# A change to a kernel

A Trainium2 kernel in raw Bass. Each change is traced through the code before it is run; then its result is given, and at the end why.

## The inputs

From the reference program:

~~~python
D_MODEL = 1024
BATCH = 1
SEQ = 512
DEPTH = 1
CTX_LEN = 256
GRID_W = 64
D_MIX = D_MODEL
RW_WIDTH = D_MIX // 2
RW_HEAD = 64
RW_HEADS = RW_WIDTH // RW_HEAD
DECAY_LORA = 64
AAA_LORA = 64
MLA_WIDTH = D_MIX - RW_WIDTH
MLA_HEADS = 8
QK_NOPE = 64
QK_ROPE = 32
QK_DIM = QK_NOPE + QK_ROPE
V_HEAD = MLA_WIDTH // MLA_HEADS
Q_LORA = 384
KV_LORA = 256
AXIS_DIM = QK_ROPE // 2
ROPE_THETA = 10000.0
Q_BLOCK = 128
NORM_EPS = 1e-6
LNX_EPS = 64e-5
ATTN_SCALE = QK_DIM ** -0.5
N_SHIFT = 3 * RW_WIDTH + 2 * DECAY_LORA + 2 * AAA_LORA
MLA_LAT = Q_LORA + KV_LORA + QK_ROPE
D_IN = N_SHIFT + RW_WIDTH + MLA_LAT + MLA_WIDTH
SPLITS = (N_SHIFT, N_SHIFT + RW_WIDTH, N_SHIFT + RW_WIDTH + MLA_LAT)
DEPTH_2 = 4
N_MIXERS = 3
HEAD_DIM = 64
MIX_WIDTH = D_MODEL
A_HEADS = 16
A_KV_HEADS = 4
A_GROUP = A_HEADS // A_KV_HEADS
A_IN = A_HEADS * HEAD_DIM + 2 * A_KV_HEADS * HEAD_DIM + MIX_WIDTH
B_HEADS = MIX_WIDTH // HEAD_DIM
WIN_H = 8
WIN_W = 16
C_HEADS = MIX_WIDTH // (2 * HEAD_DIM)
def setup_inputs(seed=0):
    out = dict(first_inputs(seed))
    for name, value in second_inputs(seed + 1).items():
        if name != "x":
            out[name + "_2"] = value
    return out
def setup_inputs(seed=0):
    import zlib
    import numpy as np
    out = dict(_drawn_inputs(seed))
    spreads = {}
    factors = {'ada_b': 3.98,
     'norm_g': 3.642,
     'rw_w2': 8.0,
     'rw_a0': 8.0,
     'rw_kk': 7.687,
     'rw_ka': 8.0,
     'rw_lnx_g': 8.0,
     'rw_lnx_b': 8.0,
     'mla_q_norm_g': 8.0,
     'mla_kv_norm_g': 8.0,
     'mla_w_uq': 4.961,
     'norm_g_2': 8.0,
     'ada_b_2': 7.901,
     'a_q_g_2': 8.0,
     'a_k_g_2': 8.0,
     'b_q_g_2': 8.0,
     'b_k_g_2': 8.0,
     'b_rpb_2': 8.0,
     'c_q_g_2': 8.0,
     'c_k_g_2': 8.0,
     'c_lam_q1_2': 64.0,
     'c_lam_k1_2': 64.0,
     'c_lam_q2_2': 7.788,
     'c_lam_k2_2': 22.007,
     'c_subln_g_2': 8.0}
    for name, (base, spread) in spreads.items():
        noise = np.random.default_rng([zlib.crc32(name.encode()), seed]).standard_normal(out[name].shape)
        drawn = base * np.exp(spread * noise) if base else spread * noise
        out[name] = jnp.asarray(drawn.astype(out[name].dtype))
    for name, factor in factors.items():
        out[name] = (out[name] * factor).astype(out[name].dtype)
    return out
~~~

## The kernel

This version passes the check below. Parts that the changes do not touch are left out, as marked.

~~~python
import math
from dataclasses import dataclass
from contextlib import ExitStack, contextmanager
import numpy as np
import concourse.bass as bass
from concourse import mybir
F32 = mybir.dt.float32
ALU = mybir.AluOpType
ACT = mybir.ActivationFunctionType
AX = mybir.AxisListType.X
P = 128
D = 1024
KT = D // P
SEQ, CTX = 512, 256
XT, CT = SEQ // P, CTX // P
NT = XT + CT
TOK = SEQ + CTX
# ... lines 18 to 20 left out
RW = 512
HEAD = 64
PAIRS = RW // P
CH = 64
XC, CC = SEQ // CH, CTX // CH
NC = XC + CC
N_SHIFT = 3 * RW + 256
SHIFT_TILES = N_SHIFT // P
# ... lines 29 to 33 left out
GAP = SEQ + 2
US = GAP + CTX
MLA_COL = N_SHIFT + RW
GM_COL = MLA_COL + Q_LORA + KV_LORA + QK_ROPE
PARAMS = [("c", 8), ("c_ctx", 8), ("c_2", 8), ("c_ctx_2", 8), ("ada_b", 24), ("norm_g", 8),
          ("ada_b_2", 96), ("norm_g_2", 32), ("mu_prev", 14), ("mu_next", 14), ("w0", 8), ("a0", 8),
# ... lines 40 to 47 left out
def shape_masks():
    s, t = np.meshgrid(np.arange(CH), np.arange(CH), indexing="ij")
# ... lines 50 to 53 left out
    rows = np.stack([out[n] for n in MASKS], 1).astype(np.float32)
    return np.concatenate([rows, rows], 0)
def shape_resets():
    r = np.ones((2, US), np.float32)
# ... lines 58 to 61 left out
    return np.broadcast_to(r[None], (P, 2, US)).copy()
def shape_rope(axis):
    n = axis // 2
    inv = (10000.0 ** (-np.arange(0, axis, 2, dtype=np.float32) / np.float32(axis))).astype(np.float32)
    tok = np.arange(SEQ)
    row, col = (tok // GRID).astype(np.float32), (tok % GRID).astype(np.float32)
    c = np.ones((TOK, 2, 2, n), np.float32)
    s = np.zeros((TOK, 2, 2, n), np.float32)
    for g, pos in enumerate((row, col)):
        ang = (pos[:, None] * inv).astype(np.float32)
        c[:SEQ, g, 0] = c[:SEQ, g, 1] = np.cos(ang)
        s[:SEQ, g, 0] = -np.sin(ang)
        s[:SEQ, g, 1] = np.sin(ang)
    both = np.stack([c, s]).reshape(2, NT, P, 4 * n)
    return np.ascontiguousarray(both.transpose(2, 0, 1, 3))
def shape_window():
    col, key = np.arange(P) % QCOLS, np.arange(KCOLS)[None]
    starts = [np.maximum(col - 8, 0), col, np.minimum(col + 8, 16)]
    m = np.stack([np.where((key >= a[:, None]) & (key < a[:, None] + 16), 0.0, -1e30) for a in starts], 1)
    late = np.stack([col >= 8, col < 8], 1)
    return np.ascontiguousarray(np.concatenate([m.reshape(P, 3 * KCOLS), late], 1).astype(np.float32))
def col_of(c):
    return c * CH if c < XC else GAP + (c - XC) * CH
# ... lines 85 to 89 left out
QCOLS, KCOLS, SPAN = 16, 32, 48
# ... lines 91 to 96 left out
    def tick(self, n=1):
        self.count += n
        return self.sem, n
    def now(self):
        return self.sem, self.count
    def at(self, n):
        return self.sem, self.base + n
class Weights:
    SLOTS = 2
    def __init__(self, prog):
        self.prog = prog
        self.slots = [prog.keep(f"weights{i}", [P, KT * WCOLS]) for i in range(self.SLOTS)]
        self.loaded = [prog.counter(f"weights_loaded{i}") for i in range(self.SLOTS)]
        self.through = []
# ... lines 111 to 116 left out
    def send(self, sync, used=None):
        until = min((self.next if used is None else used) + self.SLOTS, len(self.chunks))
        while self.sent < until:
            n = self.sent
            src, rows, width = self.chunks[n]
# ... lines 122 to 125 left out
            sync.dma_start(dst, src).then_inc(self.loaded[n % self.SLOTS].sem, 16)
            self.sent += 1
    def send_next(self, sync):
        src, rows, width = self.chunks[self.sent]
# ... lines 130 to 132 left out
        sync.dma_start(dst, src).then_inc(self.loaded[self.sent % self.SLOTS].sem, 16)
        self.sent += 1
    def get(self, eng, again=None):
# ... lines 136 to 139 left out
        eng.wait_ge(self.loaded[n % self.SLOTS].sem, 16 * (n // self.SLOTS + 1))
# ... lines 141 to 143 left out
class Program:
# ... lines 145 to 148 left out
        self.psum = self.stack.enter_context(nc.psum_tensor("psum", [P, 8 * 512], F32))
        self.stages = 0
    def keep(self, name, shape):
        return self.stack.enter_context(self.nc.sbuf_tensor(name, shape, F32))
    def counter(self, name):
        if name not in self.counters:
            self.counters[name] = Counter(self.stack.enter_context(self.nc.semaphore(name)))
        return self.counters[name]
    def bank(self, i, n=1):
        return self.psum[:, 512 * i:512 * (i + n)]
# ... lines 159 to 190 left out
def init_stage(pr):
# ... lines 192 to 196 left out
    c_v = a["ctx"].rearrange("(t p) n -> p t n", p=P)
    with pr.stage() as (block, local):
# ... lines 199 to 213 left out
        def _(dve):
# ... lines 215 to 224 left out
            m, n, r = PCOL["mu_prev"], PCOL["mu_next"], SHIFT_TILES
            link(dve.tensor_tensor(pr.mu_self[:, :], pr.par[:, m:m + r], pr.par[:, n:n + r], ALU.add))
            link(dve.tensor_scalar(pr.mu_self[:, :], pr.mu_self[:, :], -1.0, 1.0, ALU.mult, ALU.add))
            w = PCOL["w0"]
# ... lines 229 to 251 left out
def mod_operands(pr, dve, silu_w, pick, block, step, chunks=1):
# ... lines 253 to 259 left out
    at = 2 * (chunks - 1 - c)
# ... lines 261 to 276 left out
def begin_stage(pr, out_t, bias_col, g_col):
# ... lines 278 to 282 left out
    with pr.stage() as (block, local):
# ... lines 284 to 335 left out
        def _(act):
# ... lines 337 to 362 left out
            for h in range(2):
# ... lines 364 to 367 left out
                for f in (4 * h + 2, 4 * h + 3):
                    for v, cols in enumerate((slice(0, SEQ), slice(SEQ, TOK))):
# ... lines 370 to 374 left out
        def _(pool):
            pool.memset(power[:, :], -0.5).then_inc(*chained.tick())
            for i in range(NT):
                c = slice(i, i + 1)
# ... lines 379 to 383 left out
        def _(dve):
# ... lines 385 to 398 left out
            for h in range(2):
                fs, gs = slice(4 * h, 4 * h + 4), slice(8 + 4 * h, 12 + 4 * h)
# ... lines 401 to 418 left out
                for f in (4 * h, 4 * h + 1, 4 * h + 2):
                    for v, cols in enumerate((slice(0, SEQ), slice(SEQ, TOK))):
# ... lines 421 to 433 left out
def layer_in_stage(pr, layer, kind, ctx_out, q_t, k_t, v_s, z_s, follow=None):
# ... lines 435 to 468 left out
    with pr.stage() as (block, local):
# ... lines 470 to 473 left out
        at = 2 * WCOLS + (2 * NT * 64 if rope else 2 * 64)
# ... lines 475 to 605 left out
        def _(act):
            zs = 0
            def move(j):
# ... lines 609 to 615 left out
                src = pr.bank(j % 2)[:, :].rearrange("p (b t) -> p b t", b=4)
                if kind == "B" and ck == "k" and t < XT:
                    dst = k_t[:, 4 * part:4 * part + 4, 0:SEQ].rearrange("p b (r c) -> p b r c", c=GRID)
                    dst = dst[:, :, :, QCOLS * t:QCOLS * t + QCOLS]
                    src = src.rearrange("p b (r c) -> p b r c", c=QCOLS)
                act.activation(dst, src, ACT.Copy).then_inc(*moved.tick())
# ... lines 622 to 626 left out
            def read_unit(i):
# ... lines 628 to 641 left out
                else:
# ... lines 643 to 645 left out
                    act.activation(tanh_z[:, zs % 2, :], ps(i)[:, :], ACT.Tanh, scale=0.5).then_inc(*z_read.tick())
# ... lines 647 to 674 left out
        def _(pool):
# ... lines 676 to 712 left out
            def right_sums(c, piece):
                w = pr.weights.get(pool, w_next + c)
                ks = slice(2 * (piece // 4), 2 * (piece // 4) + 2)
                hs = slice(KH + 2 * (piece // 4), KH + 2 * (piece // 4) + 2)
# ... lines 717 to 737 left out
            for g in range(len(pairs) + 1):
                both = [i for i in (2 * g - 2, 2 * g - 1) if i in turn_no]
                if both:
                    mean_of(both[0])
# ... lines 742 to 744 left out
                if rope:
                    for i in both:
# ... lines 747 to 929 left out
def bring_back(pr, sync):
    src = pr.x_aside.ap().rearrange("p (t n) -> p t n", t=NT)
    sync.dma_start(pr.X[:, :, :], src).then_inc(*pr.counter("x_back").tick(16))
# ... lines 933 to 944 left out
def pair_attention(pr, local, pairs, next_mod, spare=None, entry=None):
    (scored, maxed, exped, filled, taken_a, taken_v, summed, scaled, mixed, finished, operands) = (
        pr.counter(s) for s in (
            "at_scored", "at_maxed", "at_exped", "at_turned", "at_moved_a", "at_moved_v", "at_chained", "at_weighted",
            "at_mixed", "at_stored", "mod_operands"))
# ... lines 950 to 983 left out
    def blocks_of(i):
        if joined(i):
            return [(m, CTX * t + P * kt) for m in range(2) for kt in range(2) for t in range(2)]
# ... lines 987 to 1001 left out
    def tensor(pe, part):
# ... lines 1003 to 1005 left out
        def score(i, m, a, b):
            unit = units[i]
            if joined(i):
                tile = unit["tiles"][a // CTX]
                return pe.matmul(score_at(i, m)[:, a:b], tile["q"][m], tile["k"][m], start=True, stop=True)
            return pe.matmul(score_at(i, m)[:, a:b], unit["q"][m], unit["k"][m][:, a:b], start=True, stop=True)
        def score_pair(p):
            c, d = 2 * p, 2 * p + 1
            if joined(c):
                for i in (c, d):
                    if p:
                        wait_taken(p - 1, i - c if joined(2 * p - 1) else 2 * (i - c))
                    for a in range(0, SEQ, CTX):
                        for m in (1, 0):
                            last = score(i, m, a, a + CTX)
# ... lines 1021 to 1096 left out
        def do_mix(i):
# ... lines 1098 to 1103 left out
            if joined(i):
                for kt in range(2):
                    for m in range(2):
                        x = turned_at(i, m, P * kt)
                        last = pe.matmul(OUT[64 * m:64 * m + 64, unit["at"]:unit["at"] + CTX], unit["tiles"][0]["v"][m][kt],
# ... lines 1109 to 1154 left out
    def scalar(act, part):
        def do_exp(i, m):
# ... lines 1157 to 1159 left out
            if joined(i):
                for t in range(2):
                    cols, x = slice(CTX * t, CTX * t + CTX), 2 * m + t
# ... lines 1163 to 1169 left out
        def take_step(p, e):
# ... lines 1171 to 1173 left out
            dst, src = step_out(0, e)
            act.activation(dst, src, ACT.Copy).then_inc(*taken_a.tick())
# ... lines 1176 to 1204 left out
    def vector(dve, part, beside_second=None):
# ... lines 1206 to 1216 left out
        def do_inverse(i):
# ... lines 1218 to 1220 left out
            sums = slice(0, 4 if joined(i) else 2)
            dve.reciprocal(inv[:, i % 4, sums], total[:, i % 4, sums]).then_inc(*summed.tick())
        def take_step(p, e):
# ... lines 1224 to 1226 left out
            dst, src = step_out(1, e)
            dve.tensor_copy(dst, src).then_inc(*taken_v.tick())
# ... lines 1229 to 1312 left out
def window_pairs(q_t, k_t, v_s, v_mixed, z_s):
    pairs = []
    for j in range(8):
        rows = [slice(64 * m, 64 * m + 64) for m in range(2)]
        head = [slice(64 * (2 * j + m), 64 * (2 * j + m + 1)) for m in range(2)]
        tiles = [dict(window=None, keys=CTX, q=[q_t[s, j, P * t:P * t + P] for s in rows],
# ... lines 1319 to 1322 left out
    for j in range(8):
        rows = [slice(64 * m, 64 * m + 64) for m in range(2)]
        head = [slice(64 * (2 * j + m), 64 * (2 * j + m + 1)) for m in range(2)]
        tiles = []
        for t in range(XT):
# ... lines 1328 to 1338 left out
            tiles.append(dict(window=WINDOW_KIND[t], keys=2 * CTX, q=qs, k=ks, v=vs, z=z_s[:, t, P * j:P * j + P]))
# ... lines 1340 to 1343 left out
def window_attention(pr, local, entry, q_t, k_t, v_s, z_s):
    (scored, biased, maxed, exped, filled, emptied, summed, scaled, mixed, finished, operands) = (
        pr.counter(s) for s in (
            "at_scored", "at_weighted", "at_maxed", "at_exped", "at_turned", "at_moved_a", "at_chained",
            "at_combined", "at_mixed", "at_stored", "mod_operands"))
# ... lines 1349 to 1381 left out
        return emptied.at(max((x for x in spare_users if x < at), default=0))
    final_unit = {table_of(i): i for i in range(first_x, n)}
    prob, prob2 = local("prob", [P, 3, 2 * CTX]), entry.free[:, 0:4 * CTX].rearrange("p (u k) -> p u k", u=2)
# ... lines 1385 to 1396 left out
    def beside(i, m):
        return pr.bank(2 * (i % 3) + m)[:, CTX:2 * CTX]
    def turned(i, half):
        return pr.bank(2 * (i % 3) + half)[:, 0:CTX * kts(i) // 2]
    def prob_of(i, m):
        return prob2[:, i % 2, :] if m else prob[:, i % 3, :]
    def tensor(pe, part):
        def wait_taken(i):
            pe.wait_ge(*emptied.at(fills["probs", i]))
        def do_score(i):
            if i >= 3:
                wait_taken(i - 3)
            sizes = [CTX] if i < first_x else [P, P, CTX]
# ... lines 1410 to 1424 left out
        def do_turn(i, group=None):
# ... lines 1426 to 1436 left out
            high += [(SPARE[:, CTX + 64 * x:CTX + 64 * x + 64], z) for x, z in enumerate(zs)]
# ... lines 1438 to 1486 left out
    def scalar(act, part):
# ... lines 1488 to 1494 left out
        def take_turned(i):
# ... lines 1496 to 1499 left out
            both = pr.bank(2 * (i % 3), 2).rearrange("p (h x q) -> p h x q", h=2, q=64)
            dst, src = prob_t[:, i % 2, :, 0:count, :], both[:, :, 0:count, :]
            act.activation(dst, src, ACT.Copy).then_inc(*emptied.tick())
# ... lines 1503 to 1531 left out
    def vector(dve, part, beside_second=None):
        def do_max(i, m):
# ... lines 1534 to 1540 left out
            if i in rows_at:
                half = slice(256 * m, 256 * m + 256)
# ... lines 1543 to 1555 left out
        def mix_values(x, at):
            cols, late = slice(at, at + WCOLS), window[:, 3 * KCOLS:3 * KCOLS + 2]
# ... lines 1558 to 1582 left out
    def gpsimd(pool):
        def mask_table(x):
# ... lines 1585 to 1590 left out
            for m in range(2):
                src = raw[:, m, ::-1, shift:shift + KCOLS][:, :, ::-1].rearrange("p r (x s c) -> p r x s c", x=2, s=2)
                dst = table(x)[:, m, :].rearrange("p (x r s c) -> p r x s c", x=2, r=8, s=2)
                mask = window[:, KCOLS * kind:KCOLS * kind + KCOLS].rearrange("p (x s c) -> p x s c", x=2, s=2)
                for half in range(2):
                    to = 1 - half if kind == 1 else half
                    last = pool.tensor_tensor(dst[:, :, :, to, :], src[:, :, :, half, :],
# ... lines 1598 to 1615 left out
    def sync(sp, part):
        def load_tables(j):
            if j:
                sp.wait_ge(*masked.at(6 * j))
            for m in range(2):
                src = bass.AP(pr.rpb_wide, (2 * j + m) * 15 * QCOLS * SPAN,
                              [[SPAN, P], [QCOLS * SPAN, 8], [1, SPAN]])
                sp.dma_start(raw[:, m], src).then_inc(*raw_loaded.tick(16))
# ... lines 1624 to 1663 left out
def out_sevens(pr, tiles, m_t, homes):
# ... lines 1665 to 1679 left out
    def both(u):
# ... lines 1681 to 1745 left out
    def right_late(dve, x):
# ... lines 1747 to 1751 left out
        dve.tensor_tensor(both(hi), both(hi), terms[:, 2:0:-1, :], ALU.add).then_inc(*projected.tick())
    def left_late(dve, x):
        lo = unit(x) + 1
        dve.wait_ge(*products.at(7 * x + 7))
        dve.tensor_tensor(both(lo), both(lo), terms[:, 0:2, :], ALU.add).then_inc(*projected.tick())
    return Sevens(left_sums, right_sums, seven_products, take_first, early_sum, second_sum, right_late, left_late)
def layer_out_stage(pr, m_t, z_s, k_t, v_s):
# ... lines 1759 to 1762 left out
    with pr.stage() as (block, local):
# ... lines 1764 to 1792 left out
        def _(dve):
            def gate_of(u):
                c, t = divmod(u, XT)
                cols = slice(WCOLS * c, WCOLS * c + WCOLS)
# ... lines 1797 to 1821 left out
        def _(sync):
            pr.weights.send(sync)
            for u in range(2 * XT):
                c, t = divmod(u, XT)
                cols = slice(WCOLS * c, WCOLS * c + WCOLS)
# ... lines 1827 to 1832 left out
def out_norm_stage(pr, tiles, m_t, bias_col, g_col, next_bank, columns=False, ctx_2=False):
# ... lines 1834 to 1839 left out
    loaded, fn_squared, fn_rooted, fn_chained, fn_scaled = (pr.counter(s) for s in (
# ... lines 1841 to 1846 left out
    with pr.stage() as (block, local):
# ... lines 1848 to 1907 left out
        def _(act):
# ... lines 1909 to 1927 left out
            if ctx_2:
                act.wait_ge(*loaded.at(32))
# ... lines 1930 to 1946 left out
        def _(dve):
# ... lines 1948 to 1974 left out
            for c in range(2):
                for i, t in enumerate(tiles):
                    v = 0 if t < XT else 1
                    cols = slice(WCOLS * c, WCOLS * c + WCOLS)
# ... lines 1979 to 1999 left out
        def _(pool):
# ... lines 2001 to 2005 left out
            def root_of(j):
                c = slice(j, j + 1)
# ... lines 2008 to 2014 left out
            for c in range(2):
                for i, t in enumerate(tiles):
                    cols = slice(WCOLS * c, WCOLS * c + WCOLS)
# ... lines 2018 to 2023 left out
                    if c == 1:
                        if ctx_2:
                            f = slice(i, i + 1)
# ... lines 2027 to 2031 left out
        def _(sync):
            if ctx_2:
                sync.dma_start(gain[:, :], rows_to(pr.args["final_g"], P)).then_inc(*loaded.tick(16))
                sync.dma_start(pr.X[:, XT:NT, :], pr.args["ctx_2"].rearrange("(t p) n -> p t n", p=P))\
                    .then_inc(*loaded.tick(16))
# ... lines 2037 to 2040 left out
            if ctx_2:
                sync.wait_ge(*loaded.at(32))
# ... lines 2043 to 2099 left out
def out_seven_stage(pr, tiles, m_t, z_s, k_t, v_s, bias_col, g_col, next_bank, columns=False, turns=None):
# ... lines 2101 to 2111 left out
    with pr.stage() as (block, local):
# ... lines 2113 to 2284 left out
        def _(pool):
# ... lines 2286 to 2290 left out
            def add(u):
                c, i = divmod(u, n)
                cols = slice(WCOLS * c, WCOLS * c + WCOLS)
# ... lines 2294 to 2298 left out
            def root_of(j):
                c = slice(j, j + 1)
# ... lines 2301 to 2323 left out
def first_weights(pr):
# ... lines 2325 to 2327 left out
    for c in range(4):
        pr.weights.add(a["w_in"][0], WCOLS * c, WCOLS)
    pr.weights.add(a["w_in"][0], 4 * WCOLS, MLA_COL - 4 * WCOLS)
    for c in range(4, 6):
        pr.weights.add(a["ada_w"][0], WCOLS * c, WCOLS)
    pr.weights.add(a["w_in"][0], GM_COL, RW)
    pr.weights.add(a["w_in"][0], MLA_COL, Q_LORA)
    pr.weights.add(a["w_in"][0], MLA_COL + Q_LORA, KV_LORA + QK_ROPE)
    pr.weights.add(a["w_in"][0], GM_COL, RW)
# ... lines 2337 to 2342 left out
def first_block(pr):
    a = pr.args
    with ExitStack() as st:
# ... lines 2346 to 2349 left out
        early = buf("shifted_early", [P, 3 * (PAIRS - 1), US])
        def of_pair(kind, p):
            return early[:, 3 * p + kind, :]
        latent = dict(cq_t=[of_pair(kind, 0)[:, 0:SEQ] for kind in range(3)],
                      ckv_t=[of_pair(kind, 1)[:, 0:TOK] for kind in (1, 2)],
                      kr=of_pair(0, 0)[:, SEQ:SEQ + NT * QK_ROPE].rearrange("p (t f) -> p t f", t=NT),
                      z=[of_pair(kind, p)[:, 0:RW] for kind, p in ((0, 1), (0, 2), (1, 2), (2, 2))],
                      z_early=[mix_t[:, 2, :], mix_t[:, 3, :]])
        kept = buf("kept", [P, 2 * NC * CH + NC * HEAD + XC * HEAD + 2 * PAIRS * HEAD])
        at = 2 * NC * CH + NC * HEAD + XC * HEAD
        lnx = kept[:, at:at + 2 * PAIRS * HEAD].rearrange("p (i q f) -> p i q f", i=2, q=PAIRS)
        with ExitStack() as inner:
            def ibuf(name, shape):
                return inner.enter_context(pr.nc.sbuf_tensor(name, shape, F32))
            late = ibuf("shifted_late", [P, 5, US])
            def us(f):
                kind, p = divmod(f, PAIRS)
                if kind == 3:
                    return late[:, 3 + p, :]
                return of_pair(kind, p) if p < PAIRS - 1 else late[:, kind, :]
            gate_s = mix_t[:, 4:8, :]
            masks = ibuf("masks", [P, len(MASKS), CH])
            lora = ibuf("lora_w", [P, 2, RW])
            ones = ibuf("ones", [P, P])
            b = rwkv_buffers(pr, ibuf, kept)
            shift_stage(pr, us, gate_s, masks, lora, ones, lnx, b)
            for p in range(PAIRS):
                rwkv_prepare_stage(pr, p, us, lora, ones, b, lnx, gate_s, mix_t, latent)
# ... lines 2378 to 2382 left out
        out_norm_stage(pr, list(range(XT)), mix_t, PCOL["ada_b_2"], PCOL["norm_g_2"], first_bank("A", UNITS[0]), ctx_2=True)
def shift_stage(pr, us, gate_s, masks, lora_w, ones, lnx, b):
    projected, copied, shifted, chained, cleared, tanhed, gated = (pr.counter(n) for n in (
        "pj_projected", "pj_copied", "pj_shifted", "pj_chained", "pj_cleared", "pj_tanh", "pj_gated"))
    pad_cleared, pad_loaded, pad_stored, loaded = (pr.counter(n) for n in (
# ... lines 2388 to 2392 left out
    tiles = SHIFT_TILES + RW // P
    lora = SHIFT_TILES - 2
    KH, HALF, CHALF = KT // 2, SEQ // 2, CTX // 2
# ... lines 2396 to 2399 left out
    def needs_ctx(f):
        return PAIRS <= f < SHIFT_TILES
    def x_ps(q, r):
        return pr.bank(4 * (q % 2) + r)
    def c_ps(q, r):
        return pr.bank(4 * (q % 2) + 2 + r)[:, 0:CTX]
# ... lines 2406 to 2411 left out
        at = P * ((2 * q + row) % 4)
        return w[:, KH * col:KH * col + KH, at:at + P]
    def t_block(row, h):
        ks = slice(KH * row, KH * row + KH)
# ... lines 2416 to 2422 left out
    mod_multiplied, operands, resets_loaded = (pr.counter(n) for n in ("mod_multiplied", "mod_operands", "pp_resets_loaded"))
# ... lines 2424 to 2427 left out
    widths = [4 * 64, 2 * (US + 2), 2 * P, 2 * 3 * KH * P, HALF + CHALF, 3 * HALF, 3 * CHALF]
# ... lines 2429 to 2436 left out
    with pr.stage() as (block, local):
# ... lines 2438 to 2479 left out
        def _(act):
            def gate(f):
                g = f - SHIFT_TILES
# ... lines 2483 to 2485 left out
                act.activation(tanh_g[:, g % 2, :], gate_s[:, g, :], ACT.Tanh, scale=0.5)
# ... lines 2487 to 2491 left out
            for q in range(1, tiles // 2):
                act.wait_ge(*products.at(7 * q - 6))
                if q > 1:
                    act.wait_ge(*copied.at(2 * q - 1))
                for part, dst in zip(spaces(q, 0, 0), terms):
                    last = act.activation(dst[:, 0, :], part, ACT.Copy)
                last.then_inc(*p1_out.tick())
                if q == 4:
# ... lines 2500 to 2506 stand in the diff
        def _(pool):
            def sums_of(q):
                w = pr.weights.get(pool, w_first + q // 2)
                x, s = q - 1, w_sums[:, q % 2]
                a11, a12, a21, a22 = (w_block(w, q, row, col) for row in range(2) for col in range(2))
# ... lines 2512 to 2525 left out
            src = pr.args["b_rpb_2"][0].rearrange("h r c -> (h r) c").rearrange("(p two) c -> p two c", two=2)
            pool.dma_start(pad[:, :, 48:79], src).then_inc(*pad_loaded.tick(16))
# ... lines 2528 to 2531 left out
            src = bass.AP(pr.rpb_pad, KCOLS, [[P, 240], [1, QCOLS], [1, SPAN]])
            dst = bass.AP(pr.rpb_wide, 0, [[QCOLS * SPAN, 240], [SPAN, QCOLS], [1, SPAN]])
            pool.dma_start(dst, src).then_inc(*pad_stored.tick(16))
# ... lines 2535 to 2538 left out
        def _(dve):
            for s in range(2):
                for c in (0, SEQ + 1, SEQ + 2, US + 1):
# ... lines 2542 to 2544 left out
            m, n = PCOL["mu_prev"], PCOL["mu_next"]
# ... lines 2546 to 2553 left out
            def shift(f):
                nonlocal steps
                w = US if needs_ctx(f) else SEQ
                pad, out = padded[:, f % 2, :], us(f)[:, 0:w]
# ... lines 2558 to 2567 left out
            def gate(f):
                g = f - SHIFT_TILES
# ... lines 2570 to 2573 left out
            def after(f):
                if f < SHIFT_TILES:
# ... lines 2576 to 2578 left out
            def both(q, r):
# ... lines 2580 to 2583 left out
            def homes(f):
                if f >= SHIFT_TILES:
                    out = [gate_s[:, f - SHIFT_TILES, :]]
                else:
                    out = [padded[:, f % 2, 1:1 + SEQ], padded[:, f % 2, GAP + 1:GAP + 1 + CTX]]
# ... lines 2589 to 2601 left out
            def late_sums(q):
                dve.wait_ge(*u4_out.at(q))
                dve.wait_ge(*products.at(7 * q - 1))
                for part, term, home in zip(both(q, 0), terms, homes(2 * q)):
# ... lines 2606 to 2612 left out
                for part, term, home in zip(both(q, 1), terms, homes(2 * q + 1)):
# ... lines 2614 to 2633 left out
                    dve.tensor_scalar(lam[:, 4:5], lam[:, 4:5], init, None, ALU.add)
            after(tiles - 2)
        @block.sync
        def _(sync):
            pr.weights.send_next(sync)
            for j, n in enumerate(("q1", "k1", "q2", "k2")):
# ... lines 2640 to 2654 stand in the diff
    return c + x if d == 0 else c[::-1] + x[::-1]
LATENTS = [[("z", 0), ("z", 1)],
           [("q", t) for t in range(XT)],
           [("kv", t) for t in range(NT - 1)],
           [("kv", NT - 1), ("z", 2), ("z", 3)]]
def rwkv_buffers(pr, buf, kept):
# ... lines 2661 to 2663 left out
    b = dict(a_f=in_x(0, 2, US), r_f=in_x(2 * US, 2, SEQ))
    free = 2 * US + 2 * SEQ
    b["b_f"], b["k_f"] = in_x(free, 2, US), in_x(free + 2 * US, 2, US)
# ... lines 2667 to 2678 left out
        at = 5 * big + small * i
        b[name] = work[:, at:at + small].rearrange("p (d c t) -> p d c t", d=2, c=XC)
    at = 0
    for name, n in [("resets", 2 * US)] + [(x, US) for x in ("sq", "kk", "dec", "rate", "run", "ex", "kd")] \
# ... lines 2683 to 2687 left out
    b["shift_free"] = work[:, 2 * US:5 * big + 2 * small - 2 * SEQ]
    b["silu_w"] = kept[:, 0:32 * KT].rearrange("p (k m) -> p k m", k=KT)
    b["pick"] = kept[:, 32 * KT:32 * KT + 2]
    return b
def rwkv_prepare_stage(pr, p, us, lora, ones, b, lnx, gate_s, mix_t, latent):
    (squared, norms, rooted, spread, kk_done, lora_done, exp_done, summed, exps, used,
     chained, act_chained, pool_chained, prods, bonus_ps) = (pr.counter(n) for n in (
         "pp_squared", "pp_norms", "pp_rooted", "pp_spread", "pp_kk", "pp_lora", "pp_exp",
         "pp_summed", "pp_exps", "pp_used", "pp_chained", "pp_act_chained", "pp_pool_chained",
         "pp_prods", "pp_bonus"))
    resets_loaded = pr.counter("pp_resets_loaded")
    y_chained, y_ready, y_rooted, y_squared, y_turned = (pr.counter(n) for n in (
        "rf_chained", "rf_ready", "rf_rooted", "rf_squared", "rf_turned"))
    v_turned, projected, lat_squared, lat_rooted, normed, turned, moved, z_read, lat_chained = (pr.counter(n) for n in (
        "pp_rate", "pj_projected", "pj_squared", "pj_rooted", "pj_normed", "pj_turned", "pj_moved", "pj_z_read",
# ... lines 2703 to 2709 stand in the diff
    tok_cols = [P * t for t in range(XT)] + [GAP + P * t for t in range(CT)]
    sq, kk, dec, rate, run, ex, kd, ksum = (b[n] for n in ("sq", "kk", "dec", "rate", "run", "ex", "kd", "ksum"))
    resets = b["resets"].rearrange("p (d n) -> p d n", d=2)
    units = LATENTS[p]
    lat = [x for x, u in enumerate(units) if u[0] != "z"]
    width = {"q": Q_LORA, "kv": KV_LORA}
    columns = {"q": Q_LORA, "kv": KV_LORA + QK_ROPE, "z": RW}
# ... lines 2717 to 2721 left out
    rows = b["lat_rows"].rearrange("p (u n) -> p u n", u=2)
    previous = p - 1
    mod_multiplied, mod_copied, mod_turned = (pr.counter(n) for n in ("mod_multiplied", "mod_copied", "mod_turned"))
    silu_w, pick = b["silu_w"], b["pick"]
    gate_rows = b["kept"][:, 512:512 + 2 * WCOLS].rearrange("p (c n) -> p c n", c=2)
# ... lines 2727 to 2733 stand in the diff
        return pr.bank(3 if x % 2 else 2)
    def read_out(x):
        if units[x][0] == "z":
            return z_read.at(sum(u[0] == "z" for u in units[:x + 1]))
        return normed.at(x + 1)
    with pr.stage() as (block, local):
# ... lines 2740 to 2742 left out
        ss, root = local("sum_squares", [P, 2, 1]), local("root", [P, 2, 1])
        @block.scalar
        def _(act):
            def decays(d):
                if d:
                    act.wait_ge(*used.at(1))
                for j, dst in enumerate((dec, rate)):
                    bias = pr.half_w0a0[:, 8 * j + 4 * d + p:8 * j + 4 * d + p + 1]
                    act.wait_ge(*lora_done.at(2 * d + j + 1))
                    x_ps, c_ps = lora_ps(j)
                    act.activation(dst[:, 0:SEQ], x_ps, ACT.Tanh, scale=0.5, bias=bias)
                    act.activation(dst[:, GAP:US], c_ps, ACT.Tanh, scale=0.5, bias=bias)\
                        .then_inc(*exp_done.tick())
            def exponentials(d):
                act.wait_ge(*summed.at(d + 1))
                act.activation(ex[:, :], ex[:, :], ACT.Exp, scale=-DECAY)
                act.activation(dec[:, :], run[:, :], ACT.Exp, scale=DECAY).then_inc(*act_chained.tick())
# ... lines 2760 to 2763 left out
                act.activation(b["end"][:, d, XC:NC],
                               run[:, GAP:US].rearrange("p (c t) -> p c t", t=CH)[:, :, e],
# ... lines 2766 to 2800 left out
            decays(0)
# ... lines 2802 to 2809 left out
            decays(1)
# ... lines 2811 to 2827 left out
                pool.tensor_scalar(ss[:, x % 2, :], ss[:, x % 2, :], 1.0 / width[units[x][0]], EPS, ALU.mult, ALU.add)\
                    .then_inc(*lat_chained.tick())
                pool.wait_ge(*lat_chained.at(x + 1))
                if x >= 2:
                    pool.wait_ge(*normed.at(x - 1))
                pool.tensor_tensor(root[:, x % 2, :], ss[:, x % 2, :], half[:, 0:1], ALU.pow).then_inc(*lat_rooted.tick())
# ... lines 2834 to 2851 stand in the diff
                    for h in range(2):
                        s = slice(64 * h, 64 * h + 64)
                        last = pe.matmul(pr.bank(h)[:, HEAD * t:HEAD * t + HEAD], sq[s, c:c + P], ones[s, 0:HEAD],
                                         start=True, stop=True)
                last.then_inc(*norms.tick())
            def spread_norms():
# ... lines 2858 to 2896 left out
            def turn_y():
                pe.wait_ge(*y_ready.at(1))
                for c in range(XC):
                    for h in range(2):
                        s = slice(64 * h, 64 * h + 64)
# ... lines 2902 to 2904 left out
            def turn_v():
                pe.wait_ge(*exp_done.at(4))
                for c in range(NC):
                    at = CH * (c % XC)
                    for h in range(2):
                        s = slice(64 * h, 64 * h + 64)
                        last = pe.matmul((v_x_ps if c < XC else v_c_ps)[s, at:at + CH],
                                         v[s, col_of(c):col_of(c) + CH], pr.eye[s, s], start=True, stop=True)
                last.then_inc(*v_turned.tick())
            def bonus_rows():
                pe.wait_ge(*prods.at(1))
                for c in range(XC):
                    for h in range(2):
                        s = slice(64 * h, 64 * h + 64)
# ... lines 2919 to 2927 stand in the diff
            else:
# ... lines 2929 to 2936 stand in the diff
                    turn(x - 1)
                if p and x == len(units) - 2:
                    turn_y()
            if p == 0:
                for c in range(2):
                    mod_columns(pe, gate_sums[:, 8 * c:8 * c + 8], gate_rows[:, c, :], pick).then_inc(*mod_turned.tick())
# ... lines 2943 to 2947 left out
        def _(dve):
# ... lines 2949 to 2954 left out
            for gap in (kk, dec, rate):
                cleared = dve.memset(gap[:, SEQ:GAP], 0.0)
# ... lines 2957 to 2970 left out
            def unit_keys():
                dve.wait_ge(*spread.at(1))
                dve.scalar_tensor_tensor(kk[:, 0:SEQ], k[:, 0:SEQ], kk_w, pr.bank(2), ALU.mult, ALU.mult)
                dve.scalar_tensor_tensor(kk[:, GAP:US], k[:, GAP:US], kk_w, pr.bank(3)[:, 0:CTX], ALU.mult, ALU.mult)\
# ... lines 2975 to 2988 left out
            for d in range(2):
                if d:
                    link(dve.memset(dec[:, SEQ:GAP], 0.0))
# ... lines 2992 to 2995 left out
                elif d == 0:
                    dve.wait_ge(*resets_loaded.at(16))
                flip = slice(None) if d == 0 else slice(None, None, -1)
# ... lines 2999 to 3042 left out
        def _(sync):
            if p:
                sync.dma_start(resets[:, :, :], pr.args["resets"]).then_inc(*resets_loaded.tick(16))
# ... lines 3046 to 3053 left out
def rwkv_core_stage(pr, p, masks, b):
# ... lines 3055 to 3088 left out
    orders = [order_of(0), order_of(1)]
    def nth(n, d):
        return 2 * n + d + 1
    with pr.stage() as (block, local):
# ... lines 3093 to 3099 left out
        halves = [slice(64 * h, 64 * h + 64) for h in range(2)]
# ... lines 3101 to 3106 left out
        W, S, Y, U = 0, 2, 4, 6
        X, B = 6, 4
        @block.tensor
        def _(pe):
            for i, job in enumerate(jobs):
# ... lines 3112 to 3114 left out
                for n, c in enumerate(chunks):
                    cols = slice(col_of(c), col_of(c) + CH)
                    for h in range(2):
                        s = slice(64 * h, 64 * h + 64)
# ... lines 3119 to 3122 left out
            def products(bank, lhs, rhs, i, half=None):
# ... lines 3124 to 3127 left out
                for c in range(a, e):
                    for h in range(2):
                        s = slice(64 * h, 64 * h + 64)
# ... lines 3131 to 3239 left out
        def _(dve):
            for i in v_jobs:
# ... lines 3242 to 3246 left out
                if name == "nt":
                    first = masks[:, MASKS.index(("up" if d == 0 else "low") + "1"), :]
                    view = dict(two=2)
                    src = out(job).rearrange("p c (s two) -> p c s two", **view)[:, :, :, 1 - d]
# ... lines 3251 to 3253 left out
                    dve.tensor_tensor(t, src, wide(single(first, 1 - d), 1, len(chunks)), ALU.mult).then_inc(*begun.tick())
# ... lines 3255 to 3351 left out
def mla_branch(pr, mix_t, latent, last_pair, kept):
    with ExitStack() as st:
# ... lines 3354 to 3356 left out
        v_s = buf("mla_v", [P, NT, RW])
# ... lines 3358 to 3366 left out
        pair_attention_stage(pr, pairs, next_mod=True, spare=kept)
def mla_heads_stage(pr, latent, q_t, k_t, v_s, mix_t, b, lnx, gate_s):
# ... lines 3369 to 3380 left out
    with pr.stage() as (block, local):
# ... lines 3382 to 3388 left out
        tanh_z = free_h[:, 0:XT * RW].rearrange("p (t f) -> p t f", t=XT)
        y_square = free_h[:, XT * RW:XT * RW + XC * HEAD].rearrange("p (c f) -> p c f", c=XC)
# ... lines 3391 to 3407 left out
        def _(pe):
# ... lines 3409 to 3418 left out
            for i, (kind, t) in enumerate(units):
                if i in (0, XT):
                    w = pr.weights.get(pe)
                    src, kk = (cq_t, 3) if kind == "q" else (ckv_t, 2)
# ... lines 3423 to 3426 left out
                for j in range(2):
                    for k in range(kk):
                        last = pe.matmul(pr.bank(2 * (i % 2) + j)[:, 0:half], src[k][:, P * t:P * t + P],
# ... lines 3430 to 3435 left out
                if i == 2:
                    pe.wait_ge(*y_ready.at(1))
                    for c in range(XC):
                        for h in range(2):
                            s = slice(64 * h, 64 * h + 64)
# ... lines 3441 to 3448 left out
        def _(act):
# ... lines 3450 to 3456 left out
            for i, (kind, t) in enumerate(units):
# ... lines 3458 to 3460 left out
                for j, ps in enumerate(views(i)):
                    hs = slice(4 * j, 4 * j + 4)
# ... lines 3463 to 3474 left out
                if XT <= i < 2 * XT:
                    act.activation(tanh_z[:, i - XT, :], latent["z"][i - XT], ACT.Tanh).then_inc(*z_read.tick())
# ... lines 3477 to 3544 left out
def grouped_pairs(pr, ctx_out, q_t, k_t, v_s, z_s):
    def tiles_of(j, queries, keys):
        g = j // 2
        kc = slice(P * keys[0], P * (keys[-1] + 1))
# ... lines 3549 to 3558 left out
def second_block(pr):
    def out_and_norm(i, m_t, z_s, k_t, v_s, tiles=tuple(range(NT)), turns=None):
        tiles = list(tiles)
        out_seven_stage(pr, tiles, m_t, z_s, k_t, v_s, PCOL["ada_b_2"] + 24 * (i + 1), PCOL["norm_g_2"] + 8 * (i + 1),
# ... lines 3563 to 3598 left out
def diff_units(q_t, k_t, v_s):
    units = []
    for queries in (range(XT, NT), range(XT)):
        keys = range(NT) if queries[0] < XT else range(XT, NT)
        kc = slice(P * keys[0], P * (keys[-1] + 1))
# ... lines 3604 to 3610 left out
def diff_attention(pr, local, entry, layer, units, o_s, z_s, m_t, head_norm):
    (scored, maxed, exped, filled, emptied, inverted, ratioed, combined, mixed, stored, operands) = (
        pr.counter(s) for s in (
            "at_scored", "at_maxed", "at_exped", "at_turned", "at_moved_a", "at_chained", "at_weighted", "at_combined",
            "at_mixed", "at_stored", "mod_operands"))
# ... lines 3616 to 3638 left out
    short = sum(u["keys"] == CTX for u in units)
# ... lines 3640 to 3659 left out
    def second_prob(i, keys):
        if i < 2:
            return entry.spare[:, CTX * i:CTX * i + keys]
# ... lines 3663 to 3926 left out
def build(nc, args, out):
    pr = Program(nc, args, out)
    a = args
    pr.X = pr.keep("x_tiles", [P, NT, D])
    pr.h_t = pr.keep("h_t", [P, KT, TOK])
    pr.par = pr.keep("params", [P, NPARAM])
    pr.eye = pr.keep("eye", [P, P])
    pr.silu_c = pr.keep("silu_c", [P, 32])
    pr.mu_self = pr.keep("mu_self", [P, SHIFT_TILES])
    pr.half_w0a0 = pr.keep("half_w0a0", [P, 16])
    pr.one_ka = pr.keep("one_ka", [P, 4])
    pr.ones = pr.keep("ones_column", [P, 2])
    pr.mod_sums = pr.keep("mod_sums", [P, 24, 2])
    pr.modulation = pr.keep("modulation", [P, 24, 2])
    pr.norm_scale = pr.keep("norm_scale", [P, 8, 2])
    pr.lam = pr.keep("lam", [P, 8])
    pr.rpb_pad = nc.dram_tensor("rpb_pad", [16 * 15 * P], F32)
    pr.x_aside = nc.dram_tensor("x_aside", [P, NT * D], F32)
    pr.rpb_wide = nc.dram_tensor("rpb_wide", [16 * 15 * QCOLS * SPAN], F32)
    pr.weights = Weights(pr)
# ... lines 3947 to 3951 left out
        if i < 3:
            for c in range(6):
                pr.weights.add(a["ada_w_2"][i + 1], WCOLS * c, WCOLS)
        for c in range(2):
            pr.weights.add(o[i // 3], WCOLS * c, WCOLS)
    init_stage(pr)
# ... lines 3958 to 3968 stand in the diff
    return np.ascontiguousarray(np.concatenate(cols, axis=1))
_PLAIN = ["x", "ctx", "ada_w", "w_in", "rw_w2", "rw_a2", "rw_lnx_g", "rw_lnx_b", "mla_w_uq", "mla_w_ukv",
          "w_out", "final_g", "ctx_2", "ada_w_2", "a_w_in_2", "a_q_g_2", "a_k_g_2", "a_w_out_2", "b_w_in_2",
          "b_q_g_2", "b_k_g_2", "b_rpb_2", "b_w_out_2", "c_w_in_2", "c_q_g_2", "c_k_g_2", "c_lam_q1_2",
          "c_lam_k1_2", "c_lam_q2_2", "c_lam_k2_2", "c_subln_g_2", "c_w_out_2"]
def kernel(**inputs):
# ... lines 3975 to 3980 stand in the diff
    arrays["params"] = host_params(inputs)
    arrays["eye"] = np.eye(P, dtype=np.float32)
    arrays["rope64"], arrays["rope32"] = shape_rope(HEAD // 2), shape_rope(QK_ROPE // 2)
    arrays["masks"], arrays["resets"], arrays["window"] = shape_masks(), shape_resets(), shape_window()
    nc = _bacc.Bacc("TRN2", target_bir_lowering=False, num_devices=1)
    args = {n: nc.dram_tensor(f"in_{n}_dram", a.shape, mybir.dt.from_np(a.dtype), kind="ExternalInput").ap()
            for n, a in arrays.items()}
    out = nc.dram_tensor("out_dram", (SEQ, D), F32, kind="ExternalOutput").ap()
    build(nc, args, out)
    r = _run(nc, [{f"in_{n}_dram": a for n, a in arrays.items()}], core_ids=[0])
    return r.results[0]["out_dram"].reshape(1, SEQ, D)
~~~

## The check

Each version is built for the chip and then run in the instruction-level simulator with its race detector on. The run must end, and the outputs must be finite and agree with the reference within bounds. A version can fail by a data race, a semaphore race, a deadlock, NaN or inf, wrong values, a read of memory that it has not written, or a refusal by the build. The simulator fills memory that was never written with NaN and refuses most reads of bytes that still belong to an earlier tile.

## Change 1, to the kernel above

~~~diff
--- before.py
+++ after.py
@@ -2500,7 +2500,9 @@
                     act.wait_ge(*lam_dots.at(1))
                     act.activation(lam[:, 2:4], lam[:, 0:2], ACT.Exp).then_inc(*lam_exps.tick())
             act.wait_ge(*shifted.at(SHIFT_TILES))
-            act.activation(us(lora), us(lora), ACT.Tanh)
+            for d in range(2):
+                decays = us(lora + d)[0:64, :]
+                act.activation(decays, decays, ACT.Tanh)
             for f in range(SHIFT_TILES, tiles):
                 gate(f)
         @block.gpsimd
@@ -2640,15 +2642,16 @@
                 sync.dma_start(vec[:, j, :], rows_to(a[f"c_lam_{n}_2"][0], P)).then_inc(*lam_loaded.tick(16))
             sync.dma_start(masks[:, :, :], a["masks"]).then_inc(*loaded.tick(16))
             sync.dma_start(resets[:, :, :], a["resets"]).then_inc(*resets_loaded.tick(16))
-            sync.dma_start(lora_w[:, 0, :], a["rw_w2"][0].rearrange("d e f -> (d e) f")).then_inc(*loaded.tick(16))
-            sync.dma_start(lora_w[:, 1, :], a["rw_a2"][0].rearrange("d e f -> (d e) f")).then_inc(*loaded.tick(16))
+            for d in range(2):
+                sync.dma_start(lora_w[0:64, d, :], a["rw_w2"][0, d]).then_inc(*loaded.tick(16))
+                sync.dma_start(lora_w[64:128, d, :], a["rw_a2"][0, d]).then_inc(*loaded.tick(16))
             for i, n in enumerate(("rw_lnx_g", "rw_lnx_b")):
                 v = a[n][0].rearrange("(p s i) -> s p i", p=PAIRS, s=2)
                 for s in range(2):
                     sync.dma_start(lnx[64 * s:64 * s + 64, i, :, :], v[s].partition_broadcast(64))\
                         .then_inc(*loaded.tick(16))
             pr.weights.send(sync)
-            sync.wait_ge(*loaded.at(112))
+            sync.wait_ge(*loaded.at(144))
             sync.wait_ge(*resets_loaded.at(16))
 def order_of(d):
     c, x = list(range(XC, NC)), list(range(XC))
@@ -2703,7 +2706,6 @@
         "pj_pool_chained"))
     z_moved = pr.counter("pj_rope_loaded")
     r, k, v = us(p)[:, 0:SEQ], us(PAIRS + p), us(2 * PAIRS + p)
-    w_in, a_in = us(SHIFT_TILES - 2), us(SHIFT_TILES - 1)
     kk_w = pr.par[:, PCOL["kk"] + p:PCOL["kk"] + p + 1]
     ka_w = pr.par[:, PCOL["ka"] + p:PCOL["ka"] + p + 1]
     rk_w = pr.par[:, PCOL["rk"] + p:PCOL["rk"] + p + 1]
@@ -2727,7 +2729,7 @@
     gate_sums = pr.bank(0)[:, 0:16]
     y_ps, v_x_ps, v_c_ps, bonus_sums = pr.bank(0), pr.bank(6), pr.bank(5)[:, 0:CTX], pr.bank(4)
     def lora_ps(j):
-        return pr.bank(4 + 2 * j), pr.bank(5)[:, CTX * j:CTX * j + CTX]
+        return pr.bank(4 + 2 * j), (pr.bank(3) if j else pr.bank(5))[:, CTX * j:CTX * j + CTX]
     def lat_bank(x):
         return pr.bank(1 if x % 2 else 7)
     def turn_bank(x):
@@ -2834,18 +2836,17 @@
         @block.tensor
         def _(pe):
             def lora_part(d, j, ctx):
-                s = slice(64 * d, 64 * d + 64)
-                src = (w_in, a_in)[j]
-                return pe.matmul(lora_ps(j)[ctx], lora[s, j, P * p:P * p + P], src[s, GAP:US] if ctx else src[s, 0:SEQ],
+                s = slice(64 * j, 64 * j + 64)
+                src = us(SHIFT_TILES - 2 + d)
+                return pe.matmul(lora_ps(j)[ctx], lora[s, d, P * p:P * p + P], src[s, GAP:US] if ctx else src[s, 0:SEQ],
                                  start=True, stop=True)
-            def lora_decay(d):
+            def decay_and_rate(d):
                 if d:
                     pe.wait_ge(*exp_done.at(2))
                 lora_part(d, 0, 0)
-                lora_part(d, 0, 1)
+                lora_part(d, 1, 0)
+                lora_part(d, 0, 1).then_inc(*lora_done.tick())
                 lora_part(d, 1, 1).then_inc(*lora_done.tick())
-            def lora_rate(d):
-                lora_part(d, 1, 0).then_inc(*lora_done.tick())
             def norm_sums():
                 pe.wait_ge(*squared.at(1))
                 for t, c in enumerate(tok_cols):
@@ -2919,9 +2920,8 @@
                         last = pe.matmul(bonus_sums[s, CH * c:CH * c + CH], ksum[s, CH * c:CH * c + CH],
                                          ones[s, 0:HEAD], start=True, stop=True)
                 last.then_inc(*bonus_ps.tick())
-            lora_decay(0)
+            decay_and_rate(0)
             norm_sums()
-            lora_rate(0)
             if p == 0:
                 second_mod_sums()
                 spread_norms()
@@ -2929,8 +2929,7 @@
                 project(0, 0, 3)
                 spread_norms()
                 project(0, 3, KT)
-            lora_decay(1)
-            lora_rate(1)
+            decay_and_rate(1)
             for x in range(1 if p else 0, len(units)):
                 project(x)
                 if x and x - 1 in lat:
@@ -3958,11 +3957,16 @@
     first_block(pr)
     second_block(pr)
     pr.stack.close()
+def by_direction(x):
+    at = 3 * RW
+    w, a = x[..., at:at + 128], x[..., at + 128:at + 256]
+    both = np.concatenate([w[..., 0:64], a[..., 0:64], w[..., 64:128], a[..., 64:128]], -1)
+    return np.ascontiguousarray(np.concatenate([x[..., 0:at], both, x[..., N_SHIFT:]], -1))
 def host_params(inputs):
     sources = {"c": inputs["c"], "c_ctx": inputs["c_ctx"], "c_2": inputs["c_2"], "c_ctx_2": inputs["c_ctx_2"],
                "ada_b": inputs["ada_b"], "norm_g": inputs["norm_g"], "ada_b_2": inputs["ada_b_2"],
-               "norm_g_2": inputs["norm_g_2"], "mu_prev": inputs["shift_mu"][0, 0],
-               "mu_next": inputs["shift_mu"][0, 1], "w0": inputs["rw_w0"], "a0": inputs["rw_a0"],
+               "norm_g_2": inputs["norm_g_2"], "mu_prev": by_direction(inputs["shift_mu"][0, 0]),
+               "mu_next": by_direction(inputs["shift_mu"][0, 1]), "w0": inputs["rw_w0"], "a0": inputs["rw_a0"],
                "kk": inputs["rw_kk"], "ka": inputs["rw_ka"], "rk": inputs["rw_rk"],
                "q_g": inputs["mla_q_norm_g"], "kv_g": inputs["mla_kv_norm_g"]}
     cols = [np.asarray(sources[n]).reshape(-1, P).T for n, _ in PARAMS]
@@ -3975,6 +3979,7 @@
     import concourse.bacc as _bacc
     from concourse.bass_utils import run_bass_kernel_spmd as _run
     arrays = {n: np.ascontiguousarray(inputs[n]) for n in _PLAIN}
+    arrays["w_in"] = by_direction(arrays["w_in"])
     arrays["b_rpb_2"] = np.ascontiguousarray(arrays["b_rpb_2"][:, :, ::-1, ::-1])
     for n in ("x", "ctx", "ctx_2"):
         arrays[n] = arrays[n].reshape(arrays[n].shape[1:])
~~~

### Trace

1. The diff, hunk by hunk.
 - `shift_stage` ACT: Tanh on `us(lora + d)[0:64, :]` for d = 0, 1 instead of all of `us(lora)`.
 - `shift_stage` sync: four DMAs into `lora_w` halves instead of two, and the final wait goes from 112 to 144.
 - `rwkv_prepare_stage`: `w_in, a_in` removed.
 - `lora_ps(1)`: the context half moves from bank 5 columns 256:512 to bank 3 columns 256:512.
 - PE: `lora_part` slices by j and indexes by d. `decay_and_rate` replaces `lora_decay` and `lora_rate`, with four matmuls and two increments of `lora_done`. `lora_rate(0)` no longer follows `norm_sums`.
 - Host: `by_direction` permutes columns of `w_in` and the two `shift_mu` rows.

2. Is the permutation right? The old code read w of direction d at partitions 64d of tile 12 and a at 64d of tile 13, so columns from 1536 were w0, w1, a0, a1. `by_direction` gives w0, a0, w1, a1. Tile 12 becomes w0|a0 and tile 13 w1|a1. For `shift_mu`, length 1792, `x[..., N_SHIFT:]` is empty and the length stays 1792. For `w_in`, later columns keep their places. `mu_self` is derived from the permuted rows. Values agree.

3. Tanh. The w halves now sit in partitions 0:64 of tiles 12 and 13. `us(12)` and `us(13)` resolve to `late[:, 3, :]` and `late[:, 4, :]`. `needs_ctx` holds for both (4 <= f < 14), so both have width US. ACT waits `shifted.at(SHIFT_TILES)`, 14, before either read. The old code already tanhed a full US width of such a tile. Closed.

4. `lora_w`. Rows 0:64, slot d take `rw_w2[0, d]` of shape [64, 512]; rows 64:128 take `rw_a2[0, d]`. `lora[s, d, P*p:P*p+P]` with s = 64j reads w for j = 0 and a for j = 1, on the same partitions as `src[s]`. DMA count: masks 1, lora 4, lnx 4, so 9 × 16 = 144. That matches the wait; the old count was 7 × 16 = 112.

5. Increments. For d = 0, j = 0, ACT waits `lora_done.at(1)`. That tick sits on `lora_part(0, 0, 1)`, third in the queue, and the Trainium skill's TensorE page says matmuls complete in program order, so banks 4 and 5 are whole. For j = 1 it waits for 2, on the fourth matmul, which finishes banks 6 and 3. For d = 1 the counts are 3 and 4. PE waits `exp_done.at(2)` before d = 1, and that tick sits on ACT's last read of the d = 0 set. The counts hold.

6. Row tiles. j = 0 uses rows 0:64 and j = 1 rows 64:128, so neighbouring matmuls can run together. The PSUM page says different row tiles may not access one bank at once. The order of banks is 4, 6, 5, 3, all distinct, and `norm_sums` next uses banks 0 and 1. This explains the move out of bank 5.

7. Who else uses bank 3? `unit_keys` on DVE reads `pr.bank(2)` and `pr.bank(3)[:, 0:CTX]` after `spread.at(1)`, so `spread_norms` writes bank 3 columns 0:256. `turn_bank(x)` is bank 3 for odd x. The columns of `spread_norms` and `unit_keys` are disjoint from 256:512, but the skill's PSUM page says a collision between engines is by bank and quadrant, even at disjoint columns. All 128 partitions are used on both sides, so every quadrant is shared.

8. First meeting, p = 0. PE issues `decay_and_rate(0)`, `norm_sums`, `second_mod_sums`, `spread_norms`. ACT in `decays(0)` reads bank 3 columns 256:512 after `lora_done.at(2)`, the tick being `exp_done` 2. Does PE wait for `exp_done` before `spread_norms` writes bank 3? The only printed `exp_done` waits on PE are in `decay_and_rate(1)`, which comes after `spread_norms`, and in `turn_v`. The body of `spread_norms` is left out. Before the change its bank had nothing to do with `decays`, and the diff adds no wait there. An indirect order through the producer of `rooted` is not printed.

9. Second meeting. `unit_keys` reads bank 3 on DVE after `spread.at(1)`. PE reaches `decay_and_rate(1)` directly after `spread_norms` for p = 0, and after `project(0, 3, KT)` for other p. Its printed wait is `exp_done.at(2)`, an ACT event. ACT gets there through `lora_done.at(1)` and `at(2)`, both ticked before `norm_sums`. Nothing in that chain follows DVE's read. So `lora_part(1, 1, 1)` can write bank 3 columns 256:512 while DVE reads columns 0:256. In the old code the d = 1 matmuls touched only banks 4, 5 and 6, so no wait for `kk_done` was needed at that place.

10. Might PE be ordered after `unit_keys` some other way? The hidden tail of `spread_norms` would have to wait for `kk_done`, though its only printed reason (reuse of banks 2 and 3) arises later, at `turn`. Project banks are 7 and 1, which do not involve `unit_keys`. The place where DVE calls `unit_keys` is left out; no printed line ties it to `exp_done` 2.

11. Third meeting: for p = 1, `turn(1)` writes bank 3 after `decays(1)` should have read it. `decays(1)` waits `used.at(1)` from DVE. The engine and order of `normed` are left out, so this stays undecided.

12. Other operands. The bank 3 view is [128, 256] fp32, one bank. No SBUF grows. `w_in` and `a_in` have no printed use left. No step yields a hang or wrong arithmetic.

13. Weighing. Layout, counts and row tiles all hold. The weak point is bank 3, now shared by PE's second-direction rate matmul and DVE's `unit_keys` read, and by ACT's tanh read and PE's `spread_norms` write, with no printed wait between either pair. The forecast is a PSUM bank conflict reported in the first prepare stage; only unseen waits inside `second_mod_sums` or `spread_norms`, or an order through `rooted`, could clear it.

Verdict before the run: it fails with a data race (chance of passing: 36 in 100).

### Result

The version failed with a data race.

~~~text
PsumBankConflict: PSUM bank conflict (core 0): PE WRITE(psum) and the earlier Activation READ(psum) both use PSUM bank 3, partitions 0-31, and nothing orders them: the earlier instruction is Activation instruction #54 and engine PE is only synchronized with Activation instructions through #52.
Prior Instruction I-1322 : ACT Activation out=[dt.float32@rwkv_work_set+4364:[[9728, 128], [1, 256]]] in=[dt.float32@psum_set+1792:[[4096, 128], [1, 256]], dt.float32@half_w0a0_set+8:[[16, 128], [1, 1]], 0.5, 0] func=ActivationFunctionType.Tanh  update:S[pp_exp]++1
Current Instruction I-1393 :  PE Matmult out=[dt.float32@psum_set+1536:[[4096, 64], [1, 128]]] in=[dt.float32@eye_set:[[128, 128], [1, 128]], dt.float32@kk_norm_3_set+8:[[12, 128], [0, 64]]] start_tensor_calc=True stop_tensor_calc=True tile_size=(128, 64) tile_position=(0, 0) 
~~~

## Trying a fix

Step 8 found it: I-1322 is ACT's `exp_done` 2 read at 1792, bank 3 column 256; I-1393 is the `spread_norms` write at 1536. Bank 5 avoids that pair and step 9's, provided its row tiles run in turn and ACT reads after both.

~~~diff
--- before.py
+++ after.py
@@ -2730,5 +2730,5 @@
     y_ps, v_x_ps, v_c_ps, bonus_sums = pr.bank(0), pr.bank(6), pr.bank(5)[:, 0:CTX], pr.bank(4)
     def lora_ps(j):
-        return pr.bank(4 + 2 * j), (pr.bank(3) if j else pr.bank(5))[:, CTX * j:CTX * j + CTX]
+        return pr.bank(4 + 2 * j), pr.bank(5)[:, CTX * j:CTX * j + CTX]
     def lat_bank(x):
         return pr.bank(1 if x % 2 else 7)
@@ -2751,5 +2751,5 @@
                 for j, dst in enumerate((dec, rate)):
                     bias = pr.half_w0a0[:, 8 * j + 4 * d + p:8 * j + 4 * d + p + 1]
-                    act.wait_ge(*lora_done.at(2 * d + j + 1))
+                    act.wait_ge(*lora_done.at(2 * d + 2))
                     x_ps, c_ps = lora_ps(j)
                     act.activation(dst[:, 0:SEQ], x_ps, ACT.Tanh, scale=0.5, bias=bias)
@@ -2847,4 +2847,5 @@
                 lora_part(d, 1, 0)
                 lora_part(d, 0, 1).then_inc(*lora_done.tick())
+                pe.wait_ge(*lora_done.at(2 * d + 1))
                 lora_part(d, 1, 1).then_inc(*lora_done.tick())
             def norm_sums():
~~~

Bank 3 returns to its earlier users. In bank 5 the second row tile waits for the first to complete, and ACT reads only after `lora_done` 2 or 4. Each PE wait counts an increment already queued, and `exp_done.at(2)` still guards the second direction, so no cycle appears. What remains is a fault hidden behind this one, such as an unprinted wait that relied on the old order of the matmuls. Chance of passing: 87 in 100.

The patched version passed the check.

The run confirms that the patched version passes; it was not run on a chip. The patch cures the fault. It gives up overlap of the two context matmuls and ACT's start after the first increment. Calling the 1536 write `spread_norms` rests on left-out lines, so it is likely. A PE wait on `exp_done.at(2)` before `spread_norms` is another place, but leaves step 9's pair in bank 3.

## Why change 1 failed

The deciding rule is the Trainium skill's PSUM page: two engines must not touch one bank and quadrant at once, even at disjoint columns. Before the change both context halves lay in bank 5, away from bank 3, and that protected them. A chip would be harmed whenever the two accesses overlap: the page measures `PSUM_COLLISION` and wrong data (not run here).

The trace in hindsight. Steps 7 and 8 decided it, and they hold. Steps 8 and 10 met the left-out body of `spread_norms`. The result settles step 8: no sufficient wait on ACT stands before the bank 3 write. Whether its tail waits for `kk_done`, which step 10 asked, the result does not show.

Step 9's pair, `lora_part(1, 1, 1)` against DVE's `unit_keys`, was not reported by the failing run, and its place in DVE's order is not printed. Step 11's `turn(1)` stays undecided. The patched version has none of these meetings, since the rate's context half is no longer in bank 3. Step 6's concern about row tiles returns with bank 5, and the wait on `lora_done` answers it.

To carry over. When a matmul output moves to another PSUM bank, list every other user of that bank in the stage that shares a quadrant with the output, disjoint columns included, and find what orders the moved write and its reads against each of those users on another engine, by a direct wait or through a chain of waits. If the change also alters which rows the matmuls occupy, check that two row tiles of one tiling mode do not write one bank and quadrant at the same time.
